# A change to a kernel

A Trainium2 kernel in raw Bass. Each change is traced through the code before it is run; then its result is given, and at the end why.

## The inputs

From the reference program:

~~~python
D_MODEL = 1024
BATCH = 1
SEQ = 512
DEPTH = 2
RET_HEADS = 4
RET_DK = 128
RET_DV = 128
FOX_HEADS = 8
FOX_DH = 64
D_FF = 2816
CHUNK = 128
Q_BLOCK = 128
ROPE_BASE = 10000.0
EPS = 1e-6
RET_QK = RET_HEADS * RET_DK
RET_V = RET_HEADS * RET_DV
FOX_W = FOX_HEADS * FOX_DH
IN_SPLITS = (RET_QK, RET_QK, RET_V, RET_V, FOX_W, FOX_W, FOX_W, FOX_HEADS, D_MODEL, D_MODEL)
IN_COLS = sum(IN_SPLITS)
DEPTH_2 = 1
N_MEM = 256
MEM_HEADS = 4
MEM_HEAD_DIM = 128
MEM_WIDTH = MEM_HEADS * MEM_HEAD_DIM
D_RNN = 3 * D_MODEL // 4
LRU_BLOCK = 64
N_LRU_BLOCKS = D_RNN // LRU_BLOCK
CONV_WIDTH = 4
LRU_C = 8.0
DIL_GROUPS = ((128, 1), (512, 4), (2048, 16))
N_DIL_GROUPS = len(DIL_GROUPS)
HEADS_PER_GROUP = 4
DIL_HEAD_DIM = 64
N_DIL_HEADS = N_DIL_GROUPS * HEADS_PER_GROUP
DIL_QKV_WIDTH = 3 * N_DIL_HEADS * DIL_HEAD_DIM
DIL_OUT_WIDTH = HEADS_PER_GROUP * DIL_HEAD_DIM
NUM_BUCKETS = 32
MAX_DISTANCE = 2048
N_BRANCHES = 3
D_FF_2 = 4 * D_MODEL
NEG = -1e30
def setup_inputs(seed=0):
    out = dict(first_inputs(seed))
    for name, value in second_inputs(seed + 1).items():
        if name != "x":
            out[name + "_2"] = value
    return out
def setup_inputs(seed=0):
    import zlib
    import numpy as np
    out = dict(_drawn_inputs(seed))
    spreads = {}
    factors = {'norm_ffn1': 3.401,
     'ret_norm': 5.739,
     'norm_ffn2': 4.637,
     'g_mix_2': 2.947,
     'b_gate_2': 23.994,
     'conv_b_2': 3.352,
     'b_rg_a_2': 64.0,
     'b_rg_x_2': 57.054,
     'rel_bias_2': 7.714,
     'g_mem_2': 8.0,
     'g_mlp_2': 4.292}
    for name, (base, spread) in spreads.items():
        noise = np.random.default_rng([zlib.crc32(name.encode()), seed]).standard_normal(out[name].shape)
        drawn = base * np.exp(spread * noise) if base else spread * noise
        out[name] = __import__('jax').numpy.asarray(drawn.astype(out[name].dtype))
    for name, factor in factors.items():
        out[name] = (out[name] * factor).astype(out[name].dtype)
    return out
~~~

## The kernel

This version passes the check below. Parts that the changes do not touch are left out, as marked.

~~~python
from collections import deque
from contextlib import ExitStack
import numpy as np
import concourse.bass as bass
from concourse import mybir
P = 128
S = 512
TT = S // P
D = 1024
DT = D // P
EPS = 1e-6
NEG = -1e30
# ... lines 13 to 21 left out
GH, GD = 4, 64
# ... lines 23 to 29 left out
UNIT = 1024
RAW, SPLIT, AHEAD = 3, 3, 2
# ... lines 32 to 37 left out
QUARTER = UNIT // 2
LEFT, RIGHT = slice(0, S // 2), slice(S // 2, S)
FORMS = ("difference", "second", "third", "fourth")
MORE_RAW = 4
# ... lines 42 to 49 left out
    at = 0
# ... lines 51 to 63 left out
    out, first = [], 0
# ... lines 65 to 89 left out
        self.ring, self.b, self.over = ring, b, ring.over[b]
    def over_at(self, name, value):
        self.ring.over[self.b] = (name, value)
class Ring:
    def __init__(self, n):
        self.n, self.turns, self.over = n, 0, [None] * n
# ... lines 96 to 108 left out
        self.free, self.over = deque(range(n)), {}
# ... lines 110 to 122 left out
class Plan:
    def __init__(self):
        self.count = {}
        self.beats, self.prologue, self.ending = [], [], []
# ... lines 127 to 133 left out
        self.loads, self.left, self.many_banks, self.later = [], deque(), False, []
# ... lines 135 to 147 left out
    def add(self, name, by=1):
        self.count[name] = self.count.get(name, 0) + by
        return self.count[name]
    def now(self, name):
        return name, self.count.get(name, 0)
# ... lines 153 to 156 left out
    def units(self):
        return len(self.beats)
# ... lines 159 to 172 left out
    def gemm(self, name, n_k, groups, src, evict, first_k=0, n=S, rows=None, tok=None, fresh=True, more=0):
        for tiles in groups:
            g = self.groups
            self.groups += 1
            n_out = len(tiles) if rows is None else tok
            banks = others = None
            for k0, nk in unit_blocks(n_k, len(tiles)):
                i = self.units()
                cols = nk * len(tiles) * P
                at = self.cursor.get(name, 0)
                self.cursor[name] = at + P * cols
                beat = dict(i=i, name=name, at=at, cols=cols, k0=k0, nk=nk, n_k=n_k, first_k=first_k,
                            n_out=n_out, n=n, rows=rows, tiles=len(tiles), src=src.name, early=[], slots=[], tail=[],
                            bank_over=[], others_over=[], half=None, new_k={}, products=None)
                beat["load"] = self.load(i, name, at, cols, more)
                beat["load"]["last"] = i
                self.beats.append(beat)
                wide_rows = n_out * len(tiles) == 16
                awaited = any(first_k + k0 + k not in src.ready for k in range(nk))
# ... lines 192 to 202 left out
                if fresh and g == self.groups - 1 and tiles is groups[0]:
                    beat["new_k"] = {first_k + k0 + k: src.ready[first_k + k0 + k] for k in range(nk)}
# ... lines 205 to 209 left out
                for at_ in range(1, total):
                    if wide_rows and k0 + nk == n_k and at_ == total // 2:
# ... lines 212 to 214 left out
                        beat["slots"].append((at_, items))
                    while pops < n_pops and at_ >= (pops + 1) * total // (n_pops + 1):
                        pops += 1
                        if self.filler:
                            items = []
                            self.into = items
                            self.slot()
                            beat["slots"].append((at_, items))
                src.through = i + 1
                self.into = beat["tail"]
                self.item("split_hi", i=i + AHEAD)
                if self.evict_first:
                    self.flush()
                self.item("split_lo", i=i + AHEAD)
                beat["split_end"] = len(beat["tail"])
                if not beat["slots"]:
# ... lines 231 to 238 left out
                if self.left:
                    self.left.popleft()()
            outs = [(tiles[o] if rows is None else (tiles[0], o), o) for o in range(2 if wide_rows else 0, n_out)]
# ... lines 242 to 252 stand in the diff
                    if s["last"] < ld["more"] - 1:
                        s["over"], s["last"] = ("unit_used", ld["more"]), ld["more"] - 1
            b = min(range(RAW + MORE_RAW if ld["more"] else RAW), key=lambda k: slots[k]["last"])
            s = slots[b]
# ... lines 257 to 263 stand in the diff
                self.bank_over.over[b] = ring.over[0]
            self.bank_over.free.append(b)
        self.many_banks = True
    def close_banks(self):
        for b, ring in ((4, self.score[0]), (5, self.score[1]), (6, self.outp)):
            self.bank_over.free.remove(b)
            ring.over[0] = self.bank_over.over.get(b)
        self.many_banks = False
    def product_beat(self, pieces, products):
        i = self.units()
        beat = dict(i=i, early=[], slots=[], tail=[], pieces=pieces, products=products, load=None, half=None)
        self.beats.append(beat)
        self.inp.through = i + 1
        self.into = beat["tail"]
        self.flush()
        self.item("split_hi", i=i + AHEAD)
        self.item("split_lo", i=i + AHEAD)
        beat["split_end"] = len(beat["tail"])
        if self.hooks:
            self.hooks.popleft()()
        for fn in self.timed.pop(i, ()):
            fn()
        self.run_later()
        return beat
# ... lines 288 to 291 left out
    def copy_out(self, st, which, units, bank, tile, half):
        st[which] = self.add("st_copied")
        self.item("st_copy", st=st, which=which, units=units, bank=bank, tile=tile, half=half)
    def combine(self, st, which, units, bank, tile, half, copied, op):
        st[which] = self.add("st_combined")
        self.item("st_combine", st=st, which=which, units=units, bank=bank, tile=tile, half=half, copied=copied, op=op)
    def weight_sums(self, st, beat, *names):
        for which in names:
            st[which] = self.add("st_sum")
            beat["tail"].insert(beat["split_end"], dict(kind="st_sum", st=st, which=which))
            beat["split_end"] += 1
    def seven_products(self, name, out, finish):
        if not self.many_banks:
            self.open_banks()
        self.groups += 1
# ... lines 307 to 317 stand in the diff
        def piece(at, src, off, ready, n=QUARTER):
            return dict(at=at, n=n, src=src, off=off, ready=ready)
        self.product_beat([piece(0, first, 0, None, UNIT)],
                          [product("left_first", 0, sums, True), product("left_last", QUARTER, plain, True)])
        def after_first(units=self.units()):
            out["overs"] = [p.ring.over[p.b] for p in out["places"] if p.ring.over[p.b]]
            self.copy_out(st, "m1", units, sums[0], 0, LEFT)
            self.combine(st, "c11", units, plain[0], 0, LEFT, "m1", "add")
            self.bank_over[plain] = ("st_combined", st["c11"])
# ... lines 327 to 341 stand in the diff
            self.waiting.append(after_third)
        def fourth():
            first["last"] = second["last"] = self.units()
            self.product_beat([piece(0, first, QUARTER, "t4"), piece(QUARTER, second, QUARTER, None)],
                              [product("right_last", 0, sums, False, "u3"), product("fourth", QUARTER, apart, False, "c22")])
            def after_fourth(units=self.units()):
                self.copy_out(st, "c21", units, sums[0], 0, RIGHT)
                self.bank_over[sums] = ("st_copied", st["c21"])
                self.combine(st, "c12", units, apart[0], 1, LEFT, "u2", "subtract")
# ... lines 351 to 355 left out
        self.left.extend([third, fourth])
    def form_at(self, form):
        return self.forms.get(form, 0)
    def make_forms(self, delay, bias):
        start = self.stage_start = max(self.units(), 1)
        self.forms = {}
        part = self.in_part
# ... lines 363 to 365 left out
        def form(name):
            it = self.item("form", name=name, bias=bias, values=self.count["form_value"], out=self.add("form"),
                           source=self.vals.get("form_" + {"second": "difference", "fourth": "second"}.get(name, "")))
# ... lines 369 to 373 left out
        for n, work in enumerate((lambda: values(range(4)), lambda: values(range(4, DT)), lambda: form("difference"),
                                  lambda: form("second"), lambda: split("difference"), lambda: form("fourth"),
                                  lambda: split("second"), lambda: form("third"), lambda: split("third"),
# ... lines 377 to 382 left out
    def slot(self):
# ... lines 384 to 387 left out
    def drain(self):
        while self.filler:
            self.slot()
        while self.lagged:
            self.run_lagged()
    def norm_tile(self, j, gain, gain_at=0, x_at=None, kind="norm"):
# ... lines 394 to 398 left out
        part = dict(j=j, gain=gain, gain_at=gain_at, x_at=x_at, units=self.in_free, kind=kind)
# ... lines 400 to 402 left out
        part["sums"] = [self.square_sum(j, "ssum", self.ssum_place.over if j == 0 else None)]
        if kind == "final":
            part["sums"].append(self.square_sum(j, "gained"))
        return part
    def square_sum(self, j, which, over=None):
        s = dict(which=which, sq=self.add("square"), place=None, over=over)
        if j:
            s["place"] = self.tmp.take()
            s["before"] = self.vals.get(("sum", which))
            s["add"] = self.add("ssum_add")
            s["place"].over_at("ssum_add", s["add"])
            self.vals["sum", which] = s["add"]
        else:
            self.vals["sum", which] = None
        return s
    def stats(self, which, cols, n, over=D, sums=None, place=None):
        at = sums if sums is not None else ("ssum_add", self.vals["sum", which])
        turn = self.turn.take()
        it = self.item("stats", which=which, cols=cols, n=n, over=over, sums=at, turn=turn, src_place=place)
        it["mm"] = self.add("stats")
        if which == "ssum":
# ... lines 424 to 426 left out
        it["out"] = self.vals["root", cols] = self.add("rsqrt")
        return it
    def last_stats(self):
        turn, sq = self.turn.take(), self.last_square
        it = self.item("last_stats", cols="rcol", n=TT, over=D, sums=("ssum_add", self.vals["sum", "ssum"]), turn=turn,
# ... lines 432 to 434 left out
    def last_spread(self):
        it = self.item("last_spread", cols="rcol", n=TT, turn=self.turn.take(), score=self.score[0].take(),
# ... lines 437 to 439 left out
    def spread(self, cols, dst, n, dst_place=None, half=False, square=False):
# ... lines 441 to 447 left out
    def norm_hooks(self, which="ssum", cols="rcol", dst="rstd", n=TT, square=False):
# ... lines 449 to 459 left out
    def evict_rows(self, dst, key, cols="rcol"):
# ... lines 461 to 470 left out
    def feed_forward(self, w_in, w_out, n_hidden, gated, scale, after, tables=None, out_groups=None, before_last=None):
        made = False
        for piece, (first, n) in enumerate(ffn_pieces(n_hidden)):
            last = first + n == n_hidden
# ... lines 475 to 576 left out
            for i, (tiles, by_seven) in enumerate(zip(groups, seven)):
                if not by_seven:
# ... lines 579 to 584 left out
                    self.gemm(w_in, DT, [tiles], self.inp, evict, fresh=tiles is groups[0],
                              more=self.stage_start if made else 0)
# ... lines 587 to 607 left out
    def evict_residual(self, scale, after, by_root=False):
# ... lines 609 to 723 left out
    def ret_finish(self, l, h):
        o = self.vals["ret_o", h]
        b = self.tmp.take()
        sp = self.spread("hcol", "tmp", TT, b, True)
# ... lines 728 to 865 left out
        part = dict(j=j, hi=self.add("mem_hi"), lo=self.add("mem_lo"), sums=self.square_sum(j, "mem_ssum"))
# ... lines 867 to 1012 left out
    def mixing2(self):
# ... lines 1014 to 1129 left out
        for order, (branch, name, n_k, src) in enumerate((
# ... lines 1131 to 1138 left out
            for j in range(0, DT, 2):
                self.gemm("mixb", DT, [[j, j + 1]], inp, evict_gate2(branch))
                self.gemm(name, n_k, [[j, j + 1]], src, evict_branch(order))
# ... lines 1142 to 1144 left out
    def build(self):
# ... lines 1146 to 1150 left out
        def sums(*js):
# ... lines 1152 to 1156 left out
        for j in range(DT):
# ... lines 1158 to 1166 left out
            if j >= 6:
                sums(j - 5)
# ... lines 1169 to 1175 left out
        self.hooks.extend([lambda: (squares(*range(4, DT)), sums(*range(3, DT))),
# ... lines 1177 to 1208 left out
        sp = self.last_spread()
        self.stored = []
        for j in range(DT):
            on_pool = j in LAST_ON_POOL
            self.item("last_norm", j=j, pool=on_pool, spread=sp["mm"], copied=sp["copied"],
# ... lines 1214 to 1227 left out
COMPUTED = ("hi_split lo_split unit_used half_used dve_evict act_evict in_hi in_lo hid_hi hid_lo square ssum_add stats stat_in "
            "rsqrt sums_in spread rstd gated silu dve_step negc_ps negc scores top neg exp inverse p_ready turned "
            "turn_copied valued fox_hi fox_lo ret_weighted ret_square ret_copy ret_gate ret_scaled ret_hi ret_lo "
            "f_abs f_ln decay_scan forget_hi sel_r forget_lo rope_swap rope_mul rope_add rg_tanh srg gate_tanh "
            "merge_add mrg_hi mrg_lo mem_hi mem_lo bias_mm bias_row table_zero table_hi table_lo onehot_rounded small x_scaled x_scaled_pool x_gained dil_hi dil_lo mem_out memo_hi "
            "memo_lo gate_mm lru_act lru_in lru_v lru_sqrt lru_b lru_h lru_y lru_hi lru_lo gelu conv mrg2_hi mrg2_lo "
# ... lines 1234 to 1240 stand in the diff
          rg_in, w, out):
    plan = Plan().build()
    beats, n_units = plan.beats, plan.n_units
    ctx = ExitStack()
    with ctx:
# ... lines 1246 to 1258 left out
        S_ = {name: ctx.enter_context(nc.semaphore(name)) for name in COMPUTED + LOADED}
        xT_sb = sb("xT", [P, DT, S])
        in_hi, in_lo = sb("in_hi", [P, DT, S], F32R), sb("in_lo", [P, DT, S], F32R)
        raw = sb("raw", [P, RAW, UNIT])
        w_hi, w_lo = sb("w_hi", [P, SPLIT, UNIT], F32R), sb("w_lo", [P, SPLIT, UNIT], F32R)
        tmp_sb = sb("tmp", [P, NTMP, S])
# ... lines 1265 to 1272 stand in the diff
            [("gap_0", [P, 24, S], f), ("onehot", [P, 3, 2 * S], f), ("rel", [P, 3, 2 * S], f)],
            [("gap_17", [P, 24, S], f), ("onehot_r", [P, 3, 2 * S], r), ("gap_18", [P, 6, S], f), ("table_r", [P, 3, P], r)],
            [("fq", [P, 4, S], f), ("fk", [P, 4, S], f), ("rq", [P, RH, S], f), ("rk", [P, RH, S], f),
# ... lines 1276 to 1318 left out
        scratch = nc.dram_tensor("bias_by_distance", [3 * GH, 2 * S], F32, kind="Internal").ap()
        WIDE, NEAR = 2 * S, 2 * P
        wide = nc.dram_tensor("bias_rows_wide", [GH, P * (WIDE + DIL)], F32, kind="Internal").ap()
        near = nc.dram_tensor("bias_rows_near", [2 * GH, P * (NEAR + 1)], F32, kind="Internal").ap()
# ... lines 1323 to 1342 left out
        srg, silu, p1, pt1, p2 = [tiles(m[n]) for n in ("srg_t", "silu_t", "p_1", "pt_1", "p_2")]
# ... lines 1344 to 1359 left out
        def sums_of(it):
            return pt1[it["src_place"].b] if it["which"] == "pt1" else SUMS[it["which"]]
        def rstd_of(it):
            return tmp[it["dst_place"].b] if it["dst"] == "tmp" else RSTD[it["dst"]]
        def product(it, o):
            return bank[it["pair"][o]]
        def product_bank(it, o):
            return bank[it["pair"][o % 2]]
        def product_rows(it, o):
            return bank[it["pair"][o // 2]][:, (o % 2) * 256:(o % 2) * 256 + 256]
        form_hi, form_lo, form_raw = m["form_hi_t"], m["form_lo_t"], m["form_t"]
        form_values = tiles(m["form_first"]) + tiles(m["form_last"])
# ... lines 1372 to 1385 stand in the diff
            return out_pair(it["st"]["out"])[:, it["tile"], it["half"]]
        def half_bank(it):
            return bank[it["bank"]][:, 0:S // 2]
        def moving(form, k):
# ... lines 1390 to 1392 left out
            j = k + (TT if form.endswith("last") else 0)
            cut = LEFT if form.startswith("left") else RIGHT
            return in_hi[:, j, cut], in_lo[:, j, cut]
        rstd_twice = rstd_sb[:].rearrange("p (o n) -> p o n", o=1).to_broadcast([P, 2, S])
        def head_at(g, h):
            return (g * GH + h) // 2, GD * (h % 2)
        def sp_program(sp):
# ... lines 1400 to 1409 stand in the diff
                sp.dma_start(rope[:], rope_in).then_inc(S_["mixing_tables_loaded"], 16)
                sp.dma_start(sel[:], sel_in).then_inc(S_["mixing_tables_loaded"], 16)
            def lay_bias_row(gh):
                if gh == 0:
                    sp.wait_ge(S_["bias_moved"], 16 * 6)
                if gh < GH:
                    dst = wide[gh, :].rearrange("(j y) -> j y", j=P)[:, 0:WIDE]
                    src = bass.AP(tensor=scratch.tensor, offset=gh * 2 * S, ap=[[0, P], [1, WIDE]])
                else:
                    dst = near[gh - GH, :].rearrange("(j y) -> j y", j=P)[:, 0:NEAR]
                    src = bass.AP(tensor=scratch.tensor, offset=gh * 2 * S + S - P, ap=[[0, P], [1, NEAR]])
                sp.dma_start(dst, src).then_inc(S_["bias_moved"], 16)
            def load_bias(it):
                h, r_ = dil_tile(it["n"])
                if it["b"].over:
                    sp.wait_ge(S_[it["b"].over[0]], it["b"].over[1])
                else:
                    sp.wait_ge(S_["bias_moved"], it["laid"])
                b = bias[it["b"].b]
                rows = wide[h, 0:P * WIDE].rearrange("(j y) -> j y", j=P)
                for i in range(2):
                    src = near[i * GH + h, 0:P * NEAR].rearrange("(j y) -> j y", j=P)[:, P - 1:2 * P - 1]
                    sp.dma_start(tok(i, b), src).then_inc(S_[f"bias_tile_loaded_{it['n'] % 2}"], 16)
                for at, q0, q1, block in NEAR_PACKED:
                    key = S - 1 - r_ + block * P
                    sp.dma_start(b[q0:q1, at:at + P],
                                 rows[q0:q1, key:key + P]).then_inc(S_[f"bias_tile_loaded_{it['n'] % 2}"], 16)
            def work(it):
# ... lines 1438 to 1442 left out
                elif kind == "bias_by_distance":
                    g = it["g"]
                    sp.wait_ge(S_["bias_row"], it["v"][1])
                    sp.dma_start(scratch[g * GH:(g + 1) * GH, :], rel[0:GH, g, :]).then_inc(S_["bias_moved"], 16)
                elif kind == "load_memory":
                    sp.wait_ge(S_["unit_used"], plan.vals["region_units"])
                    sp.dma_start(m["memx"][:], mem_in).then_inc(S_["memory_loaded"], 16)
                elif kind == "load_bias":
                    load_bias(it)
                elif kind == "recur_gates":
                    if it["w"].over:
                        sp.wait_ge(S_[it["w"].over[0]], it["w"].over[1])
                    sp.dma_start(rgw[it["w"].b], rg_in[it["j"]]).then_inc(
                        S_[f"recurrence_weights_loaded_{it['j'] % 2}"], 16)
            sp.dma_start(vec[:], vec_in).then_inc(S_["vectors_loaded"], 16)
            first = w[beats[0]["name"]][0:P * UNIT].rearrange("(p n) -> p n", p=P)
            sp.dma_start(xT_sb[:, 0:1, :], x_in[:, 0:1, :]).then_inc(S_["input_loaded_0"], 16)
            sp.dma_start(raw[:, 0, 0:HALF], first[:, 0:HALF]).then_inc(S_["half_loaded"], 16)
            sp.dma_start(xT_sb[:, 1:2, :], x_in[:, 1:2, :]).then_inc(S_["input_loaded_1"], 16)
            sp.dma_start(raw[:, 0, HALF:UNIT], first[:, HALF:UNIT]).then_inc(S_["unit_loaded_0"], 16)
            sp.dma_start(xT_sb[:, 2:3, :], x_in[:, 2:3, :]).then_inc(S_["input_loaded_2"], 16)
            sp.dma_start(xT_sb[:, 3:4, :], x_in[:, 3:4, :]).then_inc(S_["input_loaded_3"], 16)
            load_unit(1)
            sp.dma_start(xT_sb[:, 4:6, :], x_in[:, 4:6, :]).then_inc(S_["input_loaded_4"], 16)
            sp.dma_start(xT_sb[:, 6:8, :], x_in[:, 6:8, :]).then_inc(S_["input_loaded_5"], 16)
            load_unit(2)
            sp.dma_start(ident[:], ident_in).then_inc(S_["constants_loaded"], 16)
            sp.dma_start(tri[:], tri_in).then_inc(S_["constants_loaded"], 16)
            load_unit(3)
            sp.dma_start(onehot[0:2 * NB], onehot_in).then_inc(S_["bias_moved"], 16)
            sp.dma_start(rel[0:GH], band_in).then_inc(S_["bias_moved"], 16)
            sp.dma_start(table_sb[0:2 * NB, :], table_in).then_inc(S_["bias_moved"], 16)
            for beat in beats:
                for it in beat["early"]:
                    work(it)
                for _, items in beat["slots"]:
# ... lines 1479 to 1483 left out
            for j in range(DT):
                sp.wait_ge(S_[plan.stored[j][0]], plan.stored[j][1])
                sp.dma_start(out[:, j, :], xT[j]).then_inc(S_["output_stored"], 16)
            sp.wait_ge(S_["output_stored"], 16 * DT)
        def pe_program(pe):
            def stats(it):
# ... lines 1490 to 1493 left out
                pe.wait_ge(S_[it["sums"][0]], it["sums"][1])
# ... lines 1495 to 1497 left out
            def last_stats(it):
                if it["turn"].over:
                    pe.wait_ge(S_[it["turn"].over[0]], it["turn"].over[1])
                pe.wait_ge(S_[it["sums"][0]], it["sums"][1])
# ... lines 1502 to 1669 left out
            slots = dict(stats=stats, last_stats=last_stats, last_spread=last_spread, final_gained=final_gained, spread=spread, bias_by_distance=bias_by_distance,
# ... lines 1671 to 1676 left out
            def unit(b):
                i, nk, rows = b["i"], b["nk"], b["rows"]
                hi, lo = SRC[b["src"]]
                wh = w_hi[:, i % SPLIT, 0:b["cols"]].rearrange("p (k c) -> p k c", k=nk)
                wl = w_lo[:, i % SPLIT, 0:b["cols"]].rearrange("p (k c) -> p k c", k=nk)
                todo, at = deque(b["slots"]), 0
# ... lines 1683 to 1686 left out
                else:
                    pe.wait_ge(S_["lo_split"], i + 1)
                order = [(o, k) for o in b["order"] for k in range(nk)]
                if i < AHEAD:
                    order.sort(key=lambda ok: (ok[1], ok[0]))
                for o, k in order:
                    if rows is None:
# ... lines 1694 to 1702 left out
                    if i == 0 and o == 0 and k * b["tiles"] * P == HALF:
                        pe.wait_ge(S_["lo_split"], 1)
                    if o == b["order"][0] and kk in b["new_k"]:
                        pe.wait_ge(S_[b["src"] + "_lo"], b["new_k"][kk])
                    first = b["k0"] + k == 0 and (rows is None or b["tiles"] == 4 or o % 2 == 0)
                    last = b["k0"] + k == b["n_k"] - 1
                    for step, (x, y) in enumerate(((hi[kk], wh), (lo[kk], wh), (hi[kk], wl))):
                        if rows is None:
# ... lines 1711 to 1713 left out
                        mm = pe.matmul(ps, lhs, rhs, start=first and step == 0, stop=last and step == 2,
# ... lines 1715 to 1723 left out
            def products(b):
                i = b["i"]
                pe.wait_ge(S_["lo_split"], i + 1)
                for part in b["products"]:
                    for name, value in part["over"]:
                        pe.wait_ge(S_[name], value)
                    for which in part["waits"]:
                        pe.wait_ge(S_["st_combined" if which == "c22" else "st_copied"], part["st"][which])
                    if formed.get("form_lo", 0) < part["version"]:
# ... lines 1733 to 1746 left out
            for beat in beats:
# ... lines 1748 to 1755 left out
            for it in plan.ending:
                work(it)
        def act_program(act):
            def split_unit(i):
# ... lines 1760 to 1763 left out
                if beats[i]["products"]:
                    split_pieces(i)
                    return
                ld = beats[i]["load"]
                cut = slice(0 if i else HALF, ld["cols"])
                act.wait_ge(S_[f"unit_loaded_{ld['slot']}"], ld["landed"])
                act.activation(w_hi[:, i % SPLIT, cut], raw_at(ld)[:, cut], ACT.Copy).then_inc(S_["hi_split"], 1)
            def split_pieces(i):
                for part in beats[i]["pieces"]:
# ... lines 1773 to 1779 stand in the diff
            def square_sum(x, s, scale=1.0, n=S):
                if s["place"] is None:
                    dst = SUMS[s["which"]]
# ... lines 1783 to 1789 left out
            def norm(part):
# ... lines 1791 to 1795 left out
                square_sum(xT[j], part["sums"][0])
                if part["kind"] == "final":
                    square_sum(xT[j], part["sums"][1], col("norm_final", j))
            def evict_rows(it, dst):
                act.wait_ge(S_[it["ready"][0]], it["ready"][1])
                act.wait_ge(S_["rsqrt"], it["rsqrt"])
                for part in it["parts"]:
                    t = part["t"]
                    act.activation(dst[:, t, :], product_bank(it, part["o"]), ACT.Copy,
                                   scale=COLS[it["cols"]][:, t:t + 1]).then_inc(S_["act_evict"], 1)
# ... lines 1806 to 1826 left out
            def softmax(it, p, src, scale, width):
                c = soft_sb[:, it["soft"].b, :]
                act.wait_ge(S_["neg"], it["neg"])
                act.activation(p[:, 0:width], src, ACT.Exp, bias=c[:, 1:2], scale=scale,
# ... lines 1831 to 1838 left out
            def relu_hidden(it):
                for part in it["parts"]:
                    if "relu" in part:
# ... lines 1842 to 1845 left out
                        act.activation(hidden_of(part), product(it, part["o"]), ACT.Relu).then_inc(S_["relu"], 1)
# ... lines 1847 to 1868 left out
            def work(it):
# ... lines 1870 to 1926 left out
                elif kind == "form_value":
                    act.wait_ge(S_["unit_used"], it["units"])
                    act.activation(form_values[it["j"]], xT[it["j"]], ACT.Copy,
                                   scale=gain(dict(it["part"], j=it["j"]))).then_inc(S_["form_value"], 1)
# ... lines 1931 to 2020 left out
                elif kind == "small_constants":
                    act.wait_ge(S_["dve_step"], plan.small_at)
                    act.activation(lruv[:, 1, 0:RT], lruv[:, 0, 0:RT], ACT.Exp, scale=-1.0).then_inc(S_["small"], 1)
                elif kind == "mem_tile":
# ... lines 2025 to 2029 left out
                    square_sum(memx[j], part["sums"], n=NMEM)
# ... lines 2031 to 2079 left out
            for it in plan.prologue:
                work(it)
            for beat in beats:
                for it in beat["early"]:
                    work(it)
                for _, items in beat["slots"]:
# ... lines 2086 to 2089 left out
            for it in plan.ending:
                work(it)
        def pool_program(pool):
            def square_sum(s, n=S):
                if s["place"] is None:
                    return
                dst = SUMS[s["which"]]
                pool.wait_ge(S_["square"], s["sq"])
# ... lines 2098 to 2103 stand in the diff
                    for part in it["parts"]:
                        if part["norm"]:
                            for s in part["norm"]["sums"]:
                                square_sum(s)
                        elif part["square"] and part["square"]["which"]:
# ... lines 2109 to 2114 left out
                elif kind == "mem_tile":
                    square_sum(it["part"]["sums"], NMEM)
# ... lines 2117 to 2153 left out
                        pool.wait_ge(S_["dve_evict"], part["v"])
                        pool.tensor_tensor(a, a, tmp[part["t"].b], ALU.add).then_inc(S_["merge_add"], 1)
            for it in plan.prologue:
                work(it)
# ... lines 2158 to 2163 stand in the diff
                for it in beat["tail"]:
                    work(it)
            for it in plan.ending:
                work(it)
        def dve_program(dve):
# ... lines 2169 to 2172 left out
            def split_unit(i):
                if i >= n_units:
                    return
                if beats[i]["products"]:
                    dve.wait_ge(S_["hi_split"], i + 1)
                    for part in beats[i]["pieces"]:
# ... lines 2179 to 2181 left out
                    lo.then_inc(S_["lo_split"], 1)
                    return
                ld = beats[i]["load"]
                cut = slice(0 if i else HALF, ld["cols"])
                dve.wait_ge(S_["hi_split"], i + 1)
                dve.tensor_tensor(w_lo[:, i % SPLIT, cut], raw_at(ld)[:, cut], w_hi[:, i % SPLIT, cut].bitcast(F32),
                                  ALU.subtract).then_inc(S_["lo_split"], 1)
# ... lines 2189 to 2197 left out
            def root(v, n, over, dst, first, last, more=None):
                c = [stat_sb[:, i, 0:n] for i in range(8)]
                if last > 1:
                    dve.wait_ge(S_["rsqrt"], last - 1)
                dve.tensor_scalar(c[0], v, 1.0 / over, EPS, ALU.mult, ALU.add).then_inc(S_["stat_in"], 1)
                dve.wait_ge(S_["stat_in"], first)
                if more is not None:
                    step(dve.scalar_tensor_tensor(c[6], more, 1.0 / over, c[0], ALU.mult, ALU.add))
# ... lines 2206 to 2230 left out
            def stats(it):
# ... lines 2232 to 2234 left out
                root(v, n, it["over"], COLS[it["cols"]], it["got"], it["out"])
# ... lines 2236 to 2313 left out
            def to_tmp(it, t, o):
                if t.over:
                    dve.wait_ge(S_[t.over[0]], t.over[1])
                dve.tensor_tensor(tmp[t.b], product(it, o), RSTD["rstd"], ALU.mult).then_inc(S_["dve_evict"], 1)
            def evict_hidden(it):
                dve.wait_ge(S_["unit_used"], it["units"])
                for part in it["parts"]:
                    t = hidden_of(part)
                    if it["gated"]:
# ... lines 2323 to 2325 left out
                        dve.tensor_tensor(t, product(it, part["o"]), silu[part["b"].b], ALU.mult).then_inc(S_["gated"], 1)
# ... lines 2327 to 2329 left out
                    else:
# ... lines 2331 to 2336 left out
                        dve.tensor_tensor(t, product(it, part["o"]), t, ALU.mult).then_inc(S_["gated"], 1)
# ... lines 2338 to 2380 left out
            def small_constants(it):
# ... lines 2382 to 2384 left out
                plan.small_at = steps[0]
# ... lines 2386 to 2417 left out
            def evict_lru(it):
# ... lines 2419 to 2424 left out
                dve.tensor_tensor(conv_in, product(it, it["o"][0]), RSTD["rstd"], ALU.mult).then_inc(S_["dve_evict"], 1)
# ... lines 2426 to 2436 left out
            def work(it):
# ... lines 2438 to 2446 left out
                elif kind == "first_add":
                    s = it["norm"]["sums"][0]
# ... lines 2449 to 2457 left out
                elif kind == "evict_silu":
                    dve.wait_ge(S_["rstd"], it["rstd"])
                    dve.wait_ge(S_["unit_used"], it["units"])
                    for part in it["parts"]:
                        if part["b"].over:
                            dve.wait_ge(S_[part["b"].over[0]], part["b"].over[1])
                        dve.tensor_tensor(silu[part["b"].b], product(it, part["o"]), RSTD["rstd"],
# ... lines 2465 to 2467 left out
                elif kind == "st_combine":
                    dve.wait_ge(S_["unit_used"], it["units"])
                    dve.wait_ge(S_["st_copied"], it["st"][it["copied"]])
                    dve.tensor_tensor(half_out(it), half_bank(it), half_out(it),
# ... lines 2472 to 2483 stand in the diff
                elif kind == "finish_silu":
                    pair = out_pair(it["st"]["out"])
                    dve.wait_ge(S_["rstd"], it["rstd"])
                    dve.wait_ge(S_["st_copied"], it["st"]["c21"])
                    dve.wait_ge(S_["st_combined"], it["st"]["c12"])
                    dve.tensor_tensor(pair, pair, rstd_twice, ALU.mult).then_inc(S_["dve_evict"], 1)
                elif kind == "finish_hidden":
# ... lines 2491 to 2498 left out
                    elif it["gated"]:
                        b = it["b"].b
                        dve.wait_ge(S_["silu"], it["silu"])
                        dve.tensor_tensor(pair, pair, m["silu_t"][:, b:b + 2, :], ALU.mult).then_inc(S_["gated"], 1)
# ... lines 2503 to 2512 left out
                elif kind == "form":
                    f_ = FORMS.index(it["name"]) * TT
                    dst, before = form_raw[:, f_:f_ + TT, :], form_raw[:, f_ - TT:f_, :]
                    first, last = m["form_first"], m["form_last"]
# ... lines 2517 to 2521 left out
                    if it["name"] == "difference":
                        dve.tensor_tensor(dst, first[:, :, RIGHT], last[:, :, RIGHT], ALU.subtract).then_inc(S_["form"], 1)
                    elif it["name"] == "second":
                        dve.tensor_tensor(dst, before, first[:, :, LEFT], ALU.subtract).then_inc(S_["form"], 1)
                    elif it["name"] == "third":
                        dve.tensor_tensor(dst, first[:, :, LEFT], first[:, :, RIGHT],
                                          ALU.subtract).then_inc(S_["form"], 1)
                    else:
                        dve.tensor_tensor(dst, last[:, :, LEFT], form_raw[:, TT:2 * TT, :], ALU.add).then_inc(S_["form"], 1)
# ... lines 2531 to 2539 left out
                elif kind == "evict_dv_turned":
                    dve.wait_ge(S_["rstd"], it["rstd"])
                    dve.wait_ge(S_["unit_used"], it["units"])
                    for part in it["parts"]:
# ... lines 2544 to 2546 left out
                        dve.tensor_tensor(dst, by_residue(product(it, part["o"])), by_residue(RSTD["rstd"]),
                                          ALU.mult).then_inc(S_["dve_evict"], 1)
                elif kind == "evict_residues":
                    dve.wait_ge(S_["rstd"], it["rstd"])
                    dve.wait_ge(S_["unit_used"], it["units"])
                    for part in it["parts"]:
                        dst = DST[it["dst"]][part["j"]].rearrange("p (r j) -> p r j", r=DIL)
                        dve.tensor_tensor(dst, by_residue(product(it, part["o"])), by_residue(RSTD["rstd"]),
# ... lines 2555 to 2735 left out
    for piece, g in enumerate(groups):
        out.append((0, DT, [tuple(c) if seven else c for c, seven in zip(starts(0, g), by_products(name, piece, len(g)))]))
# ... lines 2738 to 2768 left out
    for name, src, n_k in (("lru_out", "w_lru_out_2", RT), ("dil_out", "w_dil_out_2", 2),
                           ("mem_out", "w_mem_out_2", MH), ("out_b", "w_out_2", DT)):
# ... lines 2771 to 2775 left out
def pack(w, plan, ff_at=None):
    parts = []
    for k0, nk, groups in plan:
        for g in groups:
# ... lines 2780 to 2783 left out
            for k, n in unit_blocks(nk, len(g)):
                rows = w[(k0 + k) * P:(k0 + k + n) * P].reshape(n, P, -1)
                cols = []
# ... lines 2787 to 2821 left out
    return dict(onehot_in=np.concatenate([onehot, onehot]), band_in=band, ident_in=np.eye(P, dtype=f), tri_in=tri,
                decay_in=decay.astype(f), rope_in=rope.astype(f), sel_in=sel.reshape(P, FH * P))
# ... lines 2824 to 2848 left out
    for name, (src, l, plan) in plans().items():
# ... lines 2850 to 2867 left out
~~~

## The check

Each version is built for the chip and then run in the instruction-level simulator with its race detector on. The run must end, and the outputs must be finite and agree with the reference within bounds. A version can fail by a data race, a semaphore race, a deadlock, NaN or inf, wrong values, a read of memory that it has not written, or a refusal by the build. The simulator fills memory that was never written with NaN and refuses most reads of bytes that still belong to an earlier tile.

## Change 1, to the kernel above

~~~diff
--- before.py
+++ after.py
@@ -242,11 +242,11 @@
             def finish(outs=outs, units=units, banks=banks):
                 evict(outs, units if rows is None else ("unit_used", units), banks)
             self.waiting.append(finish)
-    def load(self, i, name, at, cols, more=0):
-        self.loads.append(dict(beat=i, name=name, at=at, cols=cols, last=None, more=more))
+    def load(self, i, name, at, cols, more=0, row=0, plus=None):
+        self.loads.append(dict(beat=i, name=name, at=at, cols=cols, row=row or cols, last=None, more=more, plus=plus))
         return self.loads[-1]
     def place_loads(self):
-        slots = [dict(over=None, last=b - RAW, uses=0) for b in range(RAW + MORE_RAW)]
+        slots = [dict(over=None, last=b - RAW, uses=0, adds=0) for b in range(RAW + MORE_RAW)]
         for ld in self.loads:
             if ld["more"]:
                 for s in slots[RAW:]:
@@ -257,7 +257,10 @@
             assert s["last"] < ld["beat"]
             s["uses"] += 1
             ld.update(slot=b, over=s["over"], landed=16 * s["uses"])
-            s["over"], s["last"] = ("lo_split", ld["last"] + 1), ld["last"]
+            if ld["plus"] is not None:
+                s["adds"] += 1
+                ld["added"] = 16 * s["adds"]
+            s["over"], s["last"] = ld.get("read", ("lo_split", ld["last"] + 1)), ld["last"]
     def open_banks(self):
         for b, ring in ((4, self.score[0]), (5, self.score[1]), (6, self.outp)):
             if ring.over[0]:
@@ -307,11 +310,14 @@
         i = self.units()
         at = self.cursor.get(name, 0)
         self.cursor[name] = at + 2 * P * UNIT
-        first, second = [self.load(i, name, at + k * P * UNIT, UNIT, self.stage_start) for k in range(2)]
-        st = dict(first=first, second=second, e0=i, out=out)
+        then = at + P * UNIT
+        upper = self.load(i, name, at, QUARTER, self.stage_start, row=UNIT, plus=then)
+        first = self.load(i, name, at, UNIT, self.stage_start)
+        second = self.load(i, name, then, UNIT, self.stage_start, plus=then + QUARTER)
+        st = dict(first=first, second=second, upper=upper, e0=i, out=out)
         sums = self.bank_over.take(1)
         plain = self.bank_over.take(1)
-        self.weight_sums(st, self.beats[-2], "t1", "t2")
+        self.weight_sums(st, self.beats[-2], "t2")
         def product(form, at, bank, start, *waits):
             return dict(form=form, at=at, bank=bank[0], start=start, waits=waits, st=st,
                         over=self.bank_over.overs(bank) if start else [], version=self.form_at(form))
@@ -327,15 +333,16 @@
         self.waiting.append(after_first)
         if self.left:
             self.left.popleft()()
-        self.weight_sums(st, self.beats[-1], "t3", "t4")
+        self.weight_sums(st, self.beats[-1], "t4")
+        upper["last"], upper["read"] = self.beats[-1]["i"] + AHEAD, ("st_sum", st["t4"])
         apart = self.bank_over.take(1)
-        self.product_beat([piece(0, first, 0, "t1"), piece(QUARTER, "t2", 0, "t2")],
+        self.product_beat([piece(0, upper, 0, "t2", UNIT)],
                           [product("difference", 0, apart, True), product("second", QUARTER, sums, False, "m1")])
         def after_second(units=self.units()):
             self.copy_out(st, "u2", units, sums[0], 1, LEFT)
         self.waiting.append(after_second)
         def third():
-            self.product_beat([piece(0, second, 0, "t3")], [product("third", 0, sums, False, "u2")])
+            self.product_beat([piece(0, second, 0, None)], [product("third", 0, sums, False, "u2")])
             def after_third(units=self.units()):
                 self.copy_out(st, "u3", units, sums[0], 1, RIGHT)
                 self.combine(st, "c22", units, apart[0], 1, RIGHT, "u3", "subtract")
@@ -1234,7 +1241,8 @@
             "half_hi half_lo dv_turned masked near_top ones_set act_step st_copied st_combined st_sum form_value form form_hi "
             "form_lo rooted relu").split()
 LOADED = ("vectors_loaded constants_loaded bias_moved output_stored decay_loaded mixing_tables_loaded memory_loaded "
-          "unit_loaded_0 unit_loaded_1 unit_loaded_2 unit_loaded_3 unit_loaded_4 unit_loaded_5 unit_loaded_6 input_loaded_0 input_loaded_1 input_loaded_2 input_loaded_3 "
+          "unit_loaded_0 unit_loaded_1 unit_loaded_2 unit_loaded_3 unit_loaded_4 unit_loaded_5 unit_loaded_6 "
+          "block_added_0 block_added_1 block_added_2 block_added_3 block_added_4 block_added_5 block_added_6 input_loaded_0 input_loaded_1 input_loaded_2 input_loaded_3 "
           "input_loaded_4 input_loaded_5 half_loaded "
           "recurrence_weights_loaded_0 recurrence_weights_loaded_1 bias_tile_loaded_0 bias_tile_loaded_1").split()
 def build(nc, x_in, vec_in, ident_in, tri_in, decay_in, rope_in, sel_in, mem_in, onehot_in, band_in, table_in,
@@ -1265,8 +1273,7 @@
         f, r = F32, F32R
         m = overlay(
             [("hid_hi", [P, HID, S], r), ("hid_lo", [P, HID, S], r), ("form_hi_t", [P, 4 * TT, S // 2], r),
-             ("form_lo_t", [P, 4 * TT, S // 2], r), ("silu_t", [P, 4, S], f), ("raw_more", [P, MORE_RAW, UNIT], f),
-             ("second_sum", [P, QUARTER], f)],
+             ("form_lo_t", [P, 4 * TT, S // 2], r), ("silu_t", [P, 4, S], f), ("raw_more", [P, MORE_RAW, UNIT], f)],
             [("gap_21", [P, 8, S], f), ("form_first", [P, TT, S], f), ("gap_22", [P, 8, S], f),
              ("form_last", [P, TT, S], f), ("gap_24", [P, 8, S], f), ("form_t", [P, 4 * TT, S // 2], f)],
             [("gap_23", [P, 36, S], f), ("gained_ssum", [P, S], f), ("gap_9", [P, 9, S], f), ("final_rstd", [P, S], f)],
@@ -1372,14 +1379,13 @@
         def raw_at(ld):
             return raw[:, ld["slot"], :] if ld["slot"] < RAW else m["raw_more"][:, ld["slot"] - RAW, :]
         def source(piece):
-            at = m["second_sum"][:] if piece["src"] == "t2" else raw_at(piece["src"])
-            return at[:, piece["off"]:piece["off"] + piece["n"]]
+            return raw_at(piece["src"])[:, piece["off"]:piece["off"] + piece["n"]]
         def quarter(ld, k):
             return raw_at(ld)[:, k * QUARTER:(k + 1) * QUARTER]
         def sum_of(st, which):
-            b11, b21, b12, b22 = [quarter(st[ld], k) for ld in ("first", "second") for k in range(2)]
-            t2 = m["second_sum"][:]
-            return {"t1": (b11, b11, b12), "t2": (t2, b11, b22), "t3": (b12, b12, b22), "t4": (b21, b21, t2)}[which]
+            t1, t2 = [quarter(st["upper"], k) for k in range(2)]
+            b21, b22 = [quarter(st[ld], 1) for ld in ("first", "second")]
+            return {"t2": (t2, t1, b22), "t4": (b21, b21, t2)}[which]
         def out_pair(out):
             return (m["silu_t"] if out["ring"] == "silu" else tmp_sb)[:, out["b"]:out["b"] + 2, :]
         def half_out(it):
@@ -1400,10 +1406,10 @@
             def load_unit(i):
                 for ld in plan.loads:
                     if ld["beat"] == i:
-                        src = w[ld["name"]][ld["at"]:ld["at"] + P * ld["cols"]].rearrange("(p n) -> p n", p=P)
+                        src = w[ld["name"]][ld["at"]:ld["at"] + P * ld["row"]].rearrange("(p n) -> p n", p=P)
                         if ld["over"]:
                             sp.wait_ge(S_[ld["over"][0]], ld["over"][1])
-                        sp.dma_start(raw_at(ld)[:, 0:ld["cols"]], src).then_inc(S_[f"unit_loaded_{ld['slot']}"], 16)
+                        sp.dma_start(raw_at(ld)[:, 0:ld["cols"]], src[:, 0:ld["cols"]]).then_inc(S_[f"unit_loaded_{ld['slot']}"], 16)
             def load_tables(it):
                 sp.wait_ge(S_["gated"], it["gated"])
                 sp.dma_start(decay[:], decay_in).then_inc(S_["decay_loaded"], 16)
@@ -1773,7 +1779,10 @@
                     if part["ready"]:
                         act.wait_ge(S_["st_sum"], beats[i]["products"][0]["st"][part["ready"]])
                     else:
-                        act.wait_ge(S_[f"unit_loaded_{part['src']['slot']}"], part["src"]["landed"])
+                        ld = part["src"]
+                        act.wait_ge(S_[f"unit_loaded_{ld['slot']}"], ld["landed"])
+                        if ld["plus"] is not None and part["off"] == 0:
+                            act.wait_ge(S_[f"block_added_{ld['slot']}"], ld["added"])
                     to = slice(part["at"], part["at"] + part["n"])
                     hi = act.activation(w_hi[:, i % SPLIT, to], source(part), ACT.Copy)
                 hi.then_inc(S_["hi_split"], 1)
@@ -2098,6 +2107,12 @@
                 if s["before"]:
                     pool.wait_ge(S_["ssum_add"], s["before"])
                 pool.tensor_tensor(dst, dst, tmp[s["place"].b][:, 0:n], ALU.add).then_inc(S_["ssum_add"], 1)
+            def add_block(ld):
+                src = w[ld["name"]]
+                pool.wait_ge(S_[f"unit_loaded_{ld['slot']}"], ld["landed"])
+                src = bass.AP(tensor=src.tensor, offset=src.offset + ld["plus"], ap=[[UNIT, P], [1, QUARTER]])
+                pool.dma_start(raw_at(ld)[:, 0:QUARTER], src,
+                               accum_op=ALU.add).then_inc(S_[f"block_added_{ld['slot']}"], 16)
             def work(it):
                 kind = it["kind"]
                 if kind == "evict_residual":
@@ -2158,6 +2173,9 @@
             for beat in beats:
                 for it in beat["early"]:
                     work(it)
+                for ld in plan.loads:
+                    if ld["beat"] == beat["i"] and ld["plus"] is not None:
+                        add_block(ld)
                 for _, items in beat["slots"]:
                     for it in items:
                         work(it)
@@ -2472,12 +2490,11 @@
                                       ALU.add if it["op"] == "add" else ALU.subtract).then_inc(S_["st_combined"], 1)
                 elif kind == "st_sum":
                     st, which = it["st"], it["which"]
-                    if which == "t1":
+                    if which == "t2":
+                        dve.wait_ge(S_[f"block_added_{st['upper']['slot']}"], st["upper"]["added"])
+                        dve.wait_ge(S_[f"unit_loaded_{st['second']['slot']}"], st["second"]["landed"])
+                    elif which == "t4":
                         dve.wait_ge(S_["lo_split"], st["e0"] + 1)
-                        dve.wait_ge(S_[f"unit_loaded_{st['second']['slot']}"], st["second"]["landed"])
-                    elif which == "t2":
-                        dve.wait_ge(S_["st_sum"], st["t1"])
-                    elif which == "t4":
                         dve.wait_ge(S_["st_sum"], st["t2"])
                     dst, x, y = sum_of(st, which)
                     dve.tensor_tensor(dst, x, y, ALU.add).then_inc(S_["st_sum"], 1)
~~~

### Trace

1. The hunks in order.
- `load` gains `row` and `plus`; slots gain `adds`.
- `place_loads` numbers accumulates per slot (`ld["added"]`) and takes the release condition from `ld["read"]` when present.
- `seven_products` makes three loads (`upper`, `first`, `second`) instead of two. Sums t1 and t3 vanish, t2 and t4 stay. The second beat takes all of `upper`; the third takes `second` with no `ready`.
- `LOADED` gains `block_added_0..6`.
- The overlay loses `second_sum`, the last entry of its list.
- `source` and `sum_of` are rewritten.
- SP loads `[P, cols]` out of rows of `row`.
- ACT waits on `block_added` for a piece without `ready` at offset 0 of a `plus` load.
- Pool gets `add_block`, an accumulating DMA, in beat `ld["beat"]`.
- DVE's `st_sum` waits are rewritten.

2. Algebra. Before, `first` = [b11|b21] and `second` = [b12|b22]. t1 = b11+b12, t2 = t1+b22, t3 = b12+b22, t4 = b21+t2. After: `upper` loads b11 in columns 0..511, and `plus=then` adds b12, giving t1. t2 is `(t2, t1, b22)` into columns 512..1023 of `upper`. `second` has `plus=then+QUARTER`, so b22 is added onto b12, giving t3. t4 is `(b21, b21, t2)`. The second beat's image is [t1|t2], with `difference` at 0 and `second` at QUARTER, as before. The values agree.

3. Addresses. UNIT = 1024, QUARTER = 512. SP takes `ld["at"]` to `+ P * ld["row"]` = 131072 elements, viewed [128, 1024], then columns 0:512. Pool's source is offset `src.offset + plus`, `[[UNIT, P], [1, QUARTER]]`: for `upper`, partition p reads then+1024p .. +511, which is b12. For `second` it reads then+512+1024p .. +511, which is b22; the last element is then+131071, inside the cursor's 2·P·UNIT. An ordinary load has `row = cols`, so its slice is unchanged.

4. Legality. An accumulating DMA must be issued from GpSimd; `pool.dma_start(..., accum_op=ALU.add)` is. The destination is SBUF `raw` or `raw_more` in F32, partition in dim 0, each element named once. Source and destination both look fp32. The Trainium skill says nothing may touch the accumulated bytes in flight. `unit_loaded >= landed` precedes the add, so the plain load has landed.

5. Readers of t1. DVE t2 waits `block_added_{upper slot}` and `unit_loaded_{second slot}`. It reads columns 512.. of `second` while Pool's other accumulate may write columns 0..511 of that slot: disjoint bytes. ACT's second-beat piece waits `st_sum >= t2`, hence the add. DVE's lo piece waits `hi_split`.

6. Readers of t3. ACT's third piece has `ready` None, off 0 and `plus` set, so it waits both landed and added. The fourth beat's piece of `second` is at off 512, written only by the plain load, so the landed wait suffices. `first` has `plus` None, so its `[b11|b21]` piece waits only for landing.

7. Does t4 overwrite b21 too early? The first beat's split reads all of `first`. t4 waits `lo_split >= e0+1`, which implies that beat's `hi_split`. It also waits `st_sum >= t2`, which orders the same-engine read. The fourth beat's ACT piece waits for t4. Closed.

8. Release of `upper`. `read = ("st_sum", t4)`. Its readers are ACT's split of the second beat, DVE's lo split of it, t2 and t4. With second beat s, the split sits in the tail of s-2 and t4 in the tail of s-1. DVE is strict FIFO, and the lo split waited for `hi_split`. So when t4 completes all readers are done, and both accumulates on that slot's bytes are behind. `last` = (s-1)+2 = s+1, later than needed.

9. Slot count, steady order: first 4n, third' 4n+1, second 4n+2, fourth' 4n+3. `upper` lasts to 4n+3, the pair to 4n+7. At beat 4n the previous pair (last 4n+3) is live and the previous `upper` (last 4n-1) is free: 2+3 = 5 of 7. At the start, if nothing is in `left`: first i, second i+1, next first i+2. `upper` lasts to i+2, so 3 live + 3 new = 6 of 7. A following gemm restricted to slots 0..2 can find at most the final pair there, leaving one. `assert s["last"] < ld["beat"]` holds.

10. Semaphore counts. Each slot has its own `block_added`, rising 16 per use. Could two increments overlap? The next load on the slot waits for st_sum t4, for `lo_split` of the fourth beat, or, in a `raw_more` slot at a new stage, for `unit_used`, all after the add landed. For `upper` with uses = 3, adds = 1, the wait is 48 on `unit_loaded` and 16 on `block_added`; the counters are separate. The printed names add up to well over a hundred, and with seven more they stay below the 256 on the core, of which some are reserved.

11. st_sum order. t4 of one product goes in the tail of s-1; t2 of the next in the tail of e0'-2. In the start case both fall in beat i's tail: t4 inserted first, `split_end` raised, then t2. Program order matches count order.

12. Deadlock by Pool's position? t2 is in DVE's tail of e0-2, yet `add_block` runs in Pool's beat e0, before its slots. DVE therefore waits until Pool has passed all items of beats up to e0-1 and the early items of e0. A Pool item there that waits for DVE work after t2 would close a cycle. Pool's printed kinds are `evict_residual` (only for parts with a norm or square), `mem_tile` and a merge add. In the hidden phase the printed evictions are `evict_silu`, `evict_hidden`, `st_copy`, `st_combine`, `finish_silu`, `finish_hidden` and `form`, shown on DVE and ACT. A piece following a w_out whose residual eviction had a square on Pool would be dangerous if that eviction stood in the tail of e0-1, after t2. Whether a non-last piece attaches norms is in left-out lines 475 to 607, as are Pool kinds in 2117 to 2153. The norm sums belong to the stage's end, and forms need several beats of ordinary gemm at its start, which keeps sevens away from them. No printed cycle.

13. Other cycles. ACT's split_hi(e0), in the tail of e0-2, waits for `first` landed, not for t2. split_hi of the second beat, in the tail of e0-1 or later, waits for t2, which stands in an earlier DVE tail. SP's loads for e0 wait for `lo_split` of beats at most e0-1, for a t4 in a tail no later than e0-3, or, in a `raw_more` slot, for `unit_used` of the stage's start; all precede t2. Pool's add waits only for SP. The chain SP, Pool, DVE t2, ACT is acyclic given step 12.

14. Unwritten bytes. `upper` columns 512..1023 are not loaded; t2 writes them before the ACT piece and t4 read them. Earlier readers of those bytes ended before SP's `over` wait, which reaches t2 through landed and added. `second_sum` has no printed use left, and removing a trailing entry moves nothing.

15. Weighing. Values, addresses, slots and release conditions close. The riskiest new access is Pool's accumulate into `upper`, ordered by `unit_loaded` before it and by t2's `block_added` wait after it. The remaining risk is Pool reaching beat e0 late while DVE stands at e0-2, which could hang if an unseen Pool item depends on later DVE work. The forecast is a pass.

Verdict before the run: it passes the check (chance of passing: 75 in 100).

### Result

The version passed the check. It also gave the right result on a Trainium2 chip.

## Why change 1 passed

A near version failed with a data race:

~~~text
RaceCondition: Single-core race (core 0)
READ(raw) without proper synchronization with prior op WRITE(raw) that updates unit_loaded_0 to 80, but this READ only waited on unit_loaded_0 >= 64. The prior op is SDMA packets on HWDGE queue of SP (qSPDynamicHW) engines 0,1,2,3,4,5,6,7,8,9,10,11,12,13,14,15 (#39 on engine 0).
Prior Instruction I-111 :  SP DMACopy wait:S[lo_split]>=18 out=[dt.float32@raw_set:[[3072, 128], [1, 1024]]] in=[dt.float32@w_ffn1_in0_set+2621440:[[1024, 128], [1, 1024]]] queue=qSPDynamicHW mode=Copy oob_is_err=True cce_op=AluOpType.bypass single_packet=False ant_dge_precooked=True  update:S[unit_loaded_0]+=16
[cut]
~~~

From that version to this one:

~~~diff
--- before.py
+++ after.py
@@ -261,5 +261,5 @@
                 s["adds"] += 1
                 ld["added"] = 16 * s["adds"]
-            s["over"], s["last"] = ("lo_split", ld["last"] + 1), ld["last"]
+            s["over"], s["last"] = ld.get("read", ("lo_split", ld["last"] + 1)), ld["last"]
     def open_banks(self):
         for b, ring in ((4, self.score[0]), (5, self.score[1]), (6, self.outp)):
@@ -335,6 +335,6 @@
             self.left.popleft()()
         self.weight_sums(st, self.beats[-1], "t4")
+        upper["last"], upper["read"] = self.beats[-1]["i"] + AHEAD, ("st_sum", st["t4"])
         apart = self.bank_over.take(1)
-        upper["last"] = self.units()
         self.product_beat([piece(0, upper, 0, "t2", UNIT)],
                           [product("difference", 0, apart, True), product("second", QUARTER, sums, False, "m1")])
~~~

The fragile place is the reuse of `upper`'s raw slot. DVE's t4 sum is `(b21, b21, t2)`, and t2 now lies in `upper`, so the slot stays in use until t4 has read it.

Call the second beat s. `split_lo` for s stands in the tail of s-2, while t4 is inserted at `split_end` in the tail of s-1. A release on `lo_split` of s therefore comes too early. `upper["read"] = ("st_sum", st["t4"])`, taken up by `ld.get("read", ...)`, makes SP wait for t4 itself.

The near version had `upper["last"] = self.units()` and the plain `lo_split` release. Its message fits: SP's 1024-column load into slot 0 waits `lo_split>=18`, so s = 17, and raises `unit_loaded_0` to 80 while a read had waited only for 64. The message does not name the reader; t4, in the tail of beat 16, is the likely one.

`last` = (s-1)+`AHEAD` = s+1 matters too. `split_lo` for s+1 precedes t4 in the same tail, so a load for beat s+1 in that slot, waiting for t4, would close a cycle (not run).

The deciding rule is the checker's, as the message applies it: a load that overwrites a slot must be ordered after that slot's last read. The wait order comes from the code.

The trace in hindsight. Step 8 decided it: it names t4 as the last reader and the `st_sum` release. Its words "later than needed" are false. `last` = s+1 is exactly needed, because `split_lo` for s+1 stands before t4 in the tail of s-1; a load for s+1 waiting for t4 would deadlock.

Step 12 rested on left-out Pool items and eviction lines; the pass settles its doubt for the simulator, and the correct chip run agrees. Step 8 also says that both accumulates on that slot's bytes are behind; only one goes into `upper`'s slot, and the other goes into `second`'s, which t4 does not wait for. Step 9's steady order was a guess: the printed lines of `seven_products` pop `left` once, and what pops it between one product's second beat and the next product's first is not printed. The passing build settles that the slot assertion holds.

To carry over. When a sum is moved into a load buffer, release that buffer on its last reader, and check where that reader stands among the splits in its engine's order, both for the race and for a cycle through the reload.
